# A change to a kernel

A Trainium2 kernel in raw Bass. Each change is traced through the code before it is run; then its result is given, and at the end why.

## The inputs

From the reference program:

~~~python
D_MODEL = 1024
BATCH = 1
SEQ = 1024
DEPTH = 2
GRID_W = 64
CTX_LEN = 256
N_MIXERS = 2
MIXER_MLA = 0
MIXER_CONV = 1
N_A = (DEPTH + 1) // 2
N_B = DEPTH // 2
MLA_HEADS = 8
Q_LORA = 384
KV_LORA = 128
NOPE_DIM = 128
ROPE_DIM = 64
V_DIM = 128
QK_DIM = NOPE_DIM + ROPE_DIM
ROPE_THETA = 10000.0
Q_BLOCK = 128
CONV_WIDTH = 31
FFN_DIM = 2816
FFN_CONV_WIDTH = 3
EPS = 1e-6
kernel_name = "hybrid_mla_conformer_dit_block"
_drawn_inputs = setup_inputs
def setup_inputs(seed: int = 0) -> dict:
    key = jax.random.key(seed)
    ks = iter(jax.random.split(key, 40))
    f32 = jnp.float32
    D = D_MODEL
    def nrm(shape, scale):
        return jax.random.normal(next(ks), shape, f32) * scale
    def gain(shape):
        return 1.0 + nrm(shape, 0.05)
    return {
        "x": nrm((BATCH, SEQ, D), 1.0),
        "c": nrm((BATCH, D), 1.0),
        "ctx": nrm((BATCH, CTX_LEN, D), 1.0),
        "c_ctx": nrm((D,), 1.0),
        "w_mod": nrm((DEPTH, D, 6 * D), 0.5 * D ** -0.5),
        "b_mod": nrm((DEPTH, 6 * D), 0.01),
        "g_pre_mix": gain((DEPTH, D)),
        "g_post_mix": gain((DEPTH, D)),
        "g_pre_ffn": gain((DEPTH, D)),
        "g_post_ffn": gain((DEPTH, D)),
        "mla_w_dqkv": nrm((N_A, D, Q_LORA + KV_LORA + ROPE_DIM), D ** -0.5),
        "mla_g_q": gain((N_A, Q_LORA)),
        "mla_w_uq": nrm((N_A, Q_LORA, MLA_HEADS * QK_DIM), Q_LORA ** -0.5),
        "mla_g_kv": gain((N_A, KV_LORA)),
        "mla_w_ukv": nrm((N_A, KV_LORA, MLA_HEADS * (NOPE_DIM + V_DIM)), KV_LORA ** -0.5),
        "mla_w_o": nrm((N_A, MLA_HEADS * V_DIM, D), (MLA_HEADS * V_DIM) ** -0.5),
        "cv_w_pw1": nrm((N_B, D, 2 * D), D ** -0.5),
        "cv_b_pw1": nrm((N_B, 2 * D), 0.01),
        "cv_w_dw": nrm((N_B, CONV_WIDTH, D), CONV_WIDTH ** -0.5),
        "cv_b_dw": nrm((N_B, D), 0.01),
        "cv_g_ln": gain((N_B, D)),
        "cv_b_ln": nrm((N_B, D), 0.01),
        "cv_w_pw2": nrm((N_B, D, D), D ** -0.5),
        "cv_b_pw2": nrm((N_B, D), 0.01),
        "ffn_w_up": nrm((DEPTH, D, 2 * FFN_DIM), D ** -0.5),
        "ffn_w_dw": nrm((DEPTH, FFN_CONV_WIDTH, 2 * FFN_DIM), FFN_CONV_WIDTH ** -0.5),
        "ffn_b_dw": nrm((DEPTH, 2 * FFN_DIM), 0.01),
        "ffn_w_down": nrm((DEPTH, FFN_DIM, D), FFN_DIM ** -0.5),
    }
def setup_inputs(seed=0):
    import zlib
    import numpy as np
    out = dict(_drawn_inputs(seed))
    spreads = {}
    factors = {'g_pre_mix': 3.317,
     'g_post_mix': 2.821,
     'g_post_ffn': 2.79,
     'mla_g_q': 8.0,
     'mla_g_kv': 3.296,
     'cv_b_pw1': 30.586,
     'cv_b_dw': 22.934,
     'cv_g_ln': 3.549,
     'cv_b_ln': 38.613,
     'cv_b_pw2': 28.891,
     'ffn_b_dw': 8.0}
    for name, (base, spread) in spreads.items():
        noise = np.random.default_rng([zlib.crc32(name.encode()), seed]).standard_normal(out[name].shape)
        drawn = base * np.exp(spread * noise) if base else spread * noise
        out[name] = jnp.asarray(drawn.astype(out[name].dtype))
    for name, factor in factors.items():
        out[name] = (out[name] * factor).astype(out[name].dtype)
    return out
~~~

## The kernel

This version passes the check below. Parts that the changes do not touch are left out, as marked.

~~~python
import math
from contextlib import ExitStack
import concourse.bass as bass
from concourse import mybir
P = 128
D = 1024
L = 1024
CTX = 256
KEYS = L + CTX
CB = D // P
HALF = 512
HEADS = 8
# ... lines 13 to 99 left out
    s, before = d % 8, layer * (17 if d % 8 < 4 else 16)
# ... lines 101 to 143 left out
    before = {key: max([n + 1 for n, s in enumerate(stats[:stats.index(key)]) if s[2] == key[2]], default=0) for key in stats}
# ... lines 145 to 149 left out
        self.engine, self.sem, self.n, self.term = engine, sem, 0, 0
# ... lines 151 to 163 left out
def build(nc, xT, ctxT, units, modw, vecs, ident_d, fold_d, cs_d, outT):
# ... lines 165 to 170 left out
    with ExitStack() as ctx:
# ... lines 172 to 178 left out
        S = ctx.enter_context(nc.sbuf_tensor("small", [P, NC_SMALL], F32))
        ones = ctx.enter_context(nc.sbuf_tensor("ones", [P, P], F32))
        ident = ctx.enter_context(nc.sbuf_tensor("ident", [P, P], F32))
        PS = ctx.enter_context(nc.psum_tensor("psum", [P, 8 * HALF], F32))
# ... lines 183 to 189 left out
        mm_done, mm_free = sem("mm_done"), sem("mm_free")
# ... lines 191 to 195 left out
        ctx_sq, ctx_added, kv_sq, shift_out, h_used, kr_turned, kr_folded = (
            sem("ctx_sq"), sem("ctx_added"), sem("kv_sq"), sem("shift_out"), sem("h_used"), sem("kr_turned"), sem("kr_folded"))
# ... lines 198 to 254 left out
        def bank(b, n=HALF, at=0):
# ... lines 256 to 1631 left out
        def _(pe):
# ... lines 1633 to 1638 left out
            def spin(n, b):
                for _ in range(n):
                    pe.matmul(bank(b, P), ones[:, :], ones[:, :], start=True, stop=True)
# ... lines 1642 to 1667 left out
                    mm = three(pair(par)[:, half * HALF:(half + 1) * HALF], [w(slot, p, k * P, P) for p in range(2)],
                               [h(k, p, half) for p in range(2)], k == 0, k == CB - 1)
                return mm
            def up(u, m, slot, par):
                for k in range(CB):
                    mm = up_block(u, m, slot, par, k)
                mm.then_inc(mm_done, 1)
            def first_two(u, m):
                for k in range(CB + 2):
                    if k == 6:
                        pe.wait_ge(ctx_added, 1)
                        col_sums(F_ACCX, N_B, True, True, CTX // P).then_inc(sums_out, 1)
                    if k == 8:
                        spread(CTX // P, F_RT + L, 6)
                    if k < CB:
                        pe.wait_ge(h_lo, n_h[0] + k + 1)
                        mm = up_block(u, m, slot_of(u), m % 2, k)
                        if k == CB - 1:
                            mm.then_inc(mm_done, 1)
                    if k >= 2:
                        mm = up_block(u + 1, m + 1, slot_of(u + 1), (m + 1) % 2, k - 2)
                mm.then_inc(mm_done, 1)
                n_h[0] += CB
            pe.wait_ge(const_set, 3)
            pe.sem_inc(pt_free, 4)
            pe.sem_inc(tp_lo, 2)
            pe.sem_inc(o_free, 1)
            for s in range(2):
                pe.sem_inc(o_stored[s], 16)
            pe.wait_ge(silu_c, 2)
            pe.wait_ge(small_in, 32)
            spin(16, 5)
            for k in range(CB):
                pe.wait_ge(scale_in[k // 2], 16)
                for half in range(2):
                    mm = pe.matmul(PS[0:2, half * HALF:(half + 1) * HALF], S[:, C_SC + 2 * k:C_SC + 2 * k + 2],
                                   scale_w(k)[:, half * HALF:(half + 1) * HALF], start=k == 0, stop=k == CB - 1)
            mm.then_inc(rows_done, 1)
            pe.wait_ge(row_out, 2)
            for c in range(CB):
                mm = pe.transpose(bank(6, 2, N_SCALE + 2 * c), ROWS[0:2, c * P:(c + 1) * P], ident[0:2, 0:2])
            mm.then_inc(cols_out, 1)
            spin(14, 5)
            for k in range(CB):
                if k == 2:
                    pe.wait_ge(sq_used, CB - 1)
                    col_sums(F_ACC, N_A, True, True).then_inc(sums_out, 1)
                pe.wait_ge(shift_in[k], 16)
                for half in range(2):
                    mm = pe.matmul(PS[0:2, half * HALF:(half + 1) * HALF], S[:, C_SC + 2 * k:C_SC + 2 * k + 2],
                                   shift_w(k)[:, half * HALF:(half + 1) * HALF], start=k == 0, stop=k == CB - 1)
                if k == 3:
                    spread(src=F_ACC)
            mm.then_inc(rows_done, 1)
            pe.wait_ge(row_out, 4)
            for c in range(CB):
                mm = pe.transpose(bank(6, 2, N_SHIFT + 2 * c), ROWS[0:2, c * P:(c + 1) * P], ident[0:2, 0:2])
            mm.then_inc(mod_mm, 1)
            first_two(U_DQKV, M_DQKV)
            up(2, 2, 2, 0)
            pe.wait_ge(h_lo, 2 * CB)
            pe.wait_ge(w_lo, 5)
            n_h[0] += CB
            for n in range(2):
                for k in range(CB):
                    mm = three(bank(6, CTX, n * CTX), [w(3 + n, p, k * P, P) for p in range(2)],
                               [hx(k, p) for p in range(2)], k == 0, k == CB - 1)
                mm.then_inc(mmx_done, 1)
            pe.wait_ge(sq_used, CB + 1)
            col_sums(F_ACC, N_Q, True, True).then_inc(sums_out, 1)
            for k in range(CB):
                mm = up_block(3, 3, 3, 1, k)
                if k == 3:
                    spread(src=F_SQ + L)
            mm.then_inc(mm_done, 1)
            for k in range(CB):
                up_block(4, 4, 4, 0, k).then_inc(mm_done if k == CB - 1 else h_used, 1)
                if k == 1:
                    pe.wait_ge(kv_sq, 1)
                    col_sums(F_T, N_KV, True, True, NKB).then_inc(sums_out, 1)
# ... lines 1748 to 1753 stand in the diff
                pe.matmul(bank(5, CTX), FOLD[0:ROPE, :], KRT[0:ROPE, 0:CTX], start=True, stop=True).then_inc(kr_folded, 1)
                pe.wait_ge(kr_turned, 1)
                for half in range(2):
                    mm = pe.matmul(bank(half), FOLD, KRT[:, CTX + half * HALF:CTX + (half + 1) * HALF], start=True, stop=True)
                mm.then_inc(kr_folded, 1)
            def piece(head, par, i, mods=None, first=False):
                slot = par % 2
                kind, start, width = PIECES[i]
                if i == 0:
                    pe.wait_ge(w_lo, head + (U_HEAD + 1))
                if first and i == 4:
                    pe.wait_ge(pj_free, 1)
                elif not first:
                    pe.wait_ge(pj_free, 10 * head + (i - 1))
                if mods is not None:
                    pe.wait_ge(mod_out, mods)
                out = piece_bank(i, width, first)
                if kind == "v":
                    for b in range(width // P):
                        at = start + b * P
                        mm = three(out[:, b * P:(b + 1) * P], [r(R_CKV + p * KEYS + at, P) for p in range(2)],
                                   [w(slot, p, 7 * P, P) for p in range(2)], True, True)
                elif kind == "k":
                    if isinstance(head, int) and head == 0 and i == 2:
                        pe.wait_ge(lat_lo, QLORA_B + 1)
                    mm = three(out, [w(slot, p, 6 * P, P) for p in range(2)],
                               [r(R_CKV + p * KEYS + start, width) for p in range(2)], True, True)
                else:
                    for kb in range(QLORA_B):
                        if i == 0 and isinstance(head, int) and head == 0:
                            pe.wait_ge(lat_lo, kb + 1)
                        mm = three(out, [w(slot, p, (2 * kb + (kind == "qr")) * P, P) for p in range(2)],
                                   [r(R_CQ + (p * QLORA_B + kb) * L + start, width) for p in range(2)],
                                   kb == 0, kb == QLORA_B - 1)
                mm.then_inc(pj_done, 1)
            def fold(head, i):
                kind, start, width = PIECES[i]
                if kind == "qr":
                    if i == 1 and isinstance(head, int) and head == 0:
                        pe.wait_ge(table_in, 32)
                    pe.wait_ge(pj_t, 2 * head + (start // HALF + 1))
                    pe.matmul(bank(6 + i % 2), FOLD, ROPET[start // HALF], start=True, stop=True).then_inc(fold_done, 1)
            def scores(n, par, s, head):
                if s == 0:
                    pe.wait_ge(pj_free, 10 * head + (7 if par % 2 else 5))
                if s or not (isinstance(n, int) and n == 0):
                    pe.wait_ge(s_free, 4 * n + s)
                else:
                    pe.wait_ge(lat_lo, QLORA_B + 3)
                q = (par % 2) * HALF + s * P
                for at, width in KP:
                    three(PS[:, at:at + width], [r(R_Q + p * L + q, P) for p in range(2)],
                          [r(KS[(par // 2) % 2] + p * KEYS + at, width) for p in range(2)], True, False)
                    pe.matmul(PS[:, at:at + width], r(R_Q + 2 * L + q, P), r(R_KR + KEYS + at, width), start=False, stop=False)
                    mm = pe.matmul(PS[:, at:at + width], r(R_Q + 2 * L + q, P), r(R_KR + at, width), start=False, stop=True)
                mm.then_inc(s_done, 1)
            def turn(n, par, kb):
                kbn = NKB * par + kb
                if kb == 0:
                    pe.wait_ge(p_ready, 4 * n + 4)
                pe.wait_ge(tp_lo, NKB * n + (kb + 1))
                for s in range(4):
                    mm = pe.transpose(bank(3 + kbn % 2, P, s * P), Pt(par, s)[:, kb * P:(kb + 1) * P], ident[:, :])
                mm.then_inc(tp_done, 1)
            def weigh(n, par, kb, head):
                kbn = NKB * par + kb
                pe.wait_ge(tp_lo, NKB * n + (kb + 3))
                if kb == 0:
                    pe.wait_ge(o_free, n + 1)
                    pe.wait_ge(pj_free, 10 * head + 10)
                vs, pt = VS[(par // 2) % 2] + kb * P, R_PT + (kbn % 4) * L
                mm = three(bank(5), [r(vs + p * KEYS, P) for p in range(2)], [r(pt + p * HALF, HALF) for p in range(2)],
                           kb == 0, kb == NKB - 1)
                mm.then_inc(pt_free, 1)
            def step(n, par, i, scored=True, turned=True, weighed=True):
                for s in range(4):
                    turns = list(TURNS[s]) if turned else []
                    mods = None
                    if scored:
                        scores(n, par, s, 2 * i + par // 2)
# ... lines 1834 to 1884 left out
                    for q in range(4):
                        mm = pe.matmul(bank(STAT, 1, at + q), tile[:, q * P:(q + 1) * P], ones[:, 0:1], start=n + q == 0,
                                       stop=n + 1 == len(tiles) and q == 3)
                mm.then_inc(stat_sums, 1)
            def stat_spread(out, src=DIAG):
                n_rt[0] += 1
                pe.wait_ge(stat_diag, n_rt[0])
                pe.matmul(out, ones[:, :], f(src, HALF), start=True, stop=True).then_inc(stat_rt, 1)
            def group_done(mm):
                n_mm[0] += 1
                return mm.then_inc(mm_done, 1)
            def unit_block(out, at, k, xs):
                return three(out, unit(at)[k], xs, k == 0, k == CB - 1)
            def halves(half):
                return lambda k: [h(k, p, half) for p in range(2)]
            def next_halves(half):
                return lambda k: [next_h(k, p, half) for p in range(2)]
            def mixer(b, w0, m0):
                x = halves(0)
                assert n_mm[0] == m0
                if b == 0:
                    for units, blocks in (((0, 1), range(CB - 1)), ((2, 3), range(CB - 1)), ((0, 1, 2, 3), (CB - 1,))):
                        for k in blocks:
                            pe.wait_ge(h_lo, n_h[0] + k + 1)
                            for n in units:
                                pe.wait_ge(w_lo, w0 + n + 1)
                                mm = unit_block(bank(2 * n), mixer_at(n), k, x(k))
                                if k == CB - 1:
                                    group_done(mm)
                else:
                    for k in range(CB):
                        pe.wait_ge(t_lo, T_BASE["ln", 0] + k + 1)
                        for n in range(4):
                            if k == 0:
                                pe.wait_ge(w_lo, w0 + n + 1)
                            mm = unit_block(bank(2 * n), mixer_at(n), k, x(k))
                            if k == CB - 1:
                                group_done(mm)
                        if k in (1, 4, 5, 6):
                            ln_sums(1, max(k - 3, 0))
                for n in range(4, CB):
                    pe.wait_ge(w_lo, w0 + n + 1)
                    if b and n == 4:
                        stat_spread(bank(1))
                    elif not b or n >= 6:
                        pe.wait_ge(y_out, 16 * b + n - 3)
                    for k in range(CB):
                        mm = unit_block(mixer_bank(b, 0, n), mixer_at(n), k, x(k))
                    group_done(mm)
                if b:
                    pe.wait_ge(t_lo, T_BASE["ln", 1] + CB)
                x = halves(1)
                for n in range(CB):
                    pe.wait_ge(y_out, 16 * b + n + 5)
                    for k in range(CB):
                        mm = unit_block(bank(2 * (n % 4)), mixer_at(n), k, x(k))
                        if n == 0 and k == 3:
                            stat_cols(b, 0, "y")
                        if n == 1 and k == 0:
                            stat_spread(RT_POST)
                        if n == 5 and k == 2:
                            stat_cols(b, 0, "x")
                        if n == 5 and k == 6:
                            stat_spread(RT_PRE)
                    group_done(mm)
            def prologue(b, w0, ats, first, second, evacuated):
                for q in range(4):
                    pe.wait_ge(w_lo, w0 + q + 1)
                    pe.wait_ge(y_out, 16 * b + CB + evacuated + q)
                    for k in range(CB):
                        if q == 0:
                            pe.wait_ge(t_lo, T_BASE[b, 0] + k + 1)
                        mm = unit_block(bank(2 * q), ats[q], k, first(k))
                        if q == 0 and k == 2:
                            pe.wait_ge(y_out, 16 * b + 2 * CB)
                            stat_cols(b, 1, "y")
                        if q == 0 and k == 5:
                            stat_spread(RT_POST)
                        if q == 3 and k == 3:
                            stat_cols(b, 1, "x")
# ... lines 1965 to 1970 stand in the diff
                        mm = unit_block(bank(2 * q + 1), ats[q], k, second(k))
                        if k == CB - 1:
                            group_done(mm)
                for k in range(CB):
                    mm = unit_block(bank(7), ats[3], k, second(k))
                group_done(mm)
            def ffn(layer, b):
                j0, m0, w0 = FB * layer, MAIN * layer, W_FFN[layer]
                assert n_mm[0] == M_FFN[layer]
                prologue(b - 1, w0, [R_W + q * 2 * L for q in range(4)], halves(0), halves(1), 5)
                for q in (4, 5):
                    pe.wait_ge(w_lo, w0 + q + 1)
                    pe.wait_ge(tap_v if q == 5 else tap_g, j0 + 1)
                    for half in range(2):
                        for k in range(CB):
                            mm = unit_block(bank(2 * (q - 4) + half), R_W + (q - 4) * 2 * L, k, halves(half)(k))
                        group_done(mm)
                b11, b21, b22 = [[[h(k + 4 * low, p, half) for p in range(2)] for k in range(4)] for low, half in ((0, 0), (1, 0), (1, 1))]
                t1, t2, t3, t4 = [[[T(t, k, p) for p in range(2)] for k in range(4)] for t in range(1, 5)]
                operands = [b11, t2, t1, t3, b21, b22, t4]
                for p in range(MAIN):
                    m, bk = m0 + p, BANKS[p % 2]
                    for i, (_, _, which) in enumerate(PRODUCTS):
                        pe.wait_ge(w_lo, w0 + 6 + 7 * p + i + 1)
                        if p == 0:
                            if i in (0, 1, 2):
                                pe.wait_ge(tap_g if i == 0 else tap_v, j0 + 2)
                            if i in (1, 2, 3, 6):
                                pe.wait_ge(b_lo, 16 * layer + {1: 8, 2: 4, 3: 12, 6: 16}[i])
                        elif p == 1 and i < 3:
                            pe.wait_ge(tap_g if i == 0 else tap_v, j0 + 3)
                        elif i == 0:
                            pe.wait_ge(s1_out, 5 * (m - 1))
                        elif i == 1:
                            pe.wait_ge(c_new, 2 * (m - 1))
                        elif i == 2:
                            pe.wait_ge(c_new, 2 * (m - 1) - 1)
                        if i in (3, 4, 5, 6):
                            pe.wait_ge(s1_out, 5 * m + {3: 2, 4: 1, 5: 3, 6: 4}[i])
                        start = i < 3
                        for k in range(4):
                            mm = three(bank(bk[which]), half_unit(op_slot(p, i))[k], operands[i][k], start and k == 0, k == 3, True)
                        group_done(mm)
                def down(turn, j, c):
                    i = FB * turn + j
                    if c == 0:
                        pe.wait_ge(w_lo, w0 + 139 + i + 1)
                        if turn % 2 == 0:
                            pe.wait_ge(g_lo, 2 * FB * layer + FB * (turn // 2) + j + 1)
                    return three(bank(2 * c + turn % 2), half_unit(dn_slot(i))[c], [g_at(j, p) for p in range(2)], j == 0, j == FB - 1)
                for turn in range(4):
                    assert n_mm[0] == dn_at(layer, turn)
                    for j in range(FB - 4):
                        for c in range(4):
                            if j == 0:
                                if turn == 0 and c == 1:
                                    pe.wait_ge(c_new, 2 * (m0 + MAIN) - 3)
                                if turn == 0 and c == 3:
                                    pe.wait_ge(c_new, 2 * (m0 + MAIN) - 1)
                                if turn == 1 and c == 0:
                                    pe.wait_ge(s1_out, 5 * (m0 + MAIN))
                                    pe.wait_ge(c_new, 2 * (m0 + MAIN))
                                if turn == 2:
                                    pe.wait_ge(y_out, 16 * b + c + 1)
                                if turn == 3:
                                    if c == 0:
                                        if b == 1:
                                            pe.wait_ge(t_new, T_BASE[1, 0] + CB)
                                        else:
                                            pe.wait_ge(x_new, 16 * b + CB)
                            mm = down(turn, j, c)
                        group_done(mm)
                        if turn == 2:
                            if j == 2:
                                pe.wait_ge(y_out, 16 * b + CB)
                                stat_cols(b, 0, "y")
                            if j == 4:
                                stat_spread(RT_POST)
                            if j == 15 and b == 1:
                                stat_cols(b, 0, "x")
                            if j == 17 and b == 1:
                                stat_spread(RT_PRE)
                    for c in range(4):
                        for j in range(FB - 4, FB):
                            mm = down(turn, j, c)
                            if c == 3 or j == FB - 1:
                                group_done(mm)
            def ln_sums(half, j):
                if j == 0:
                    n_stat[0] += 1
                at = 8 * (n_stat[0] % 2)
                n = SQ_INDEX["ln", half, "x", 2 * j + 1]
                pe.wait_ge(sq_pair, CB // 2 * half + j + 1)
# ... lines 2064 to 2069 stand in the diff
            prologue(1, W_PW1, [R_W + q * 2 * L for q in range(4)], next_halves(0), next_halves(1), 1)
            def conv(i):
                pe.wait_ge(u_ready, max(i, 1) + 1)
                if i >= 2:
                    pe.wait_ge(conv_free, i - 1)
                pe.wait_ge(diag_in, sum(map(pe_taps, range(i + 1))))
                n = pe_taps(i)
                for t in range(n):
                    j = HALF_TAPS - n + t
                    mm = pe.matmul(conv_out(i), tap_diag(i, t), UV[i % 2][:, j:j + HALF], start=t == 0, stop=t == n - 1)
                mm.then_inc(conv_done, 1)
            def conv_odd():
                pe.wait_ge(odd_in, HALF_TAPS - 1)
                for j in range(HALF_TAPS - 1):
                    mm = pe.matmul(ODD_SUM, odd_diag(j), UO[(CB - 1) % 2][:, j:j + HALF], start=j == 0, stop=j == HALF_TAPS - 2)
                mm.then_inc(odd_done, 1)
            for i in range(1, CB):
                if i + 1 < CB:
                    for q in (2 * i + 2, 2 * i + 3):
                        pe.wait_ge(w_lo, W_PW1 + q + 1)
                        if q % 2:
                            pe.wait_ge(sig_ready, 1 if i == 1 else i + 1)
                        elif i == 2:
                            pe.wait_ge(sig_ready, 2)
                        else:
                            pe.wait_ge(u_ready, i)
                        out = 2 if q % 2 else 6 * ((i + 1) % 2)
                        for half in range(2):
                            x = next_halves(half)
                            for k in range(CB):
                                mm = unit_block(bank(out + half), R_W + q % 4 * 2 * L, k, x(k))
                        group_done(mm)
                conv(i - 1)
            conv(CB - 1)
            conv_odd()
            assert n_mm[0] == M_PW2
            pe.wait_ge(conv_sum, 1)
            for half in range(2):
                pe.matmul(mean(half), ones[:, :], f(CONV_SUM + half * HALF, HALF), start=True, stop=False)
            pe.wait_ge(conv_free, CB)
            for half in range(2):
                pe.matmul(mean(half), ones[:, :], A_half(CB - 1, half), start=False, stop=True).then_inc(mean_out, 1)
            spin(6, 5)
            for j in range(4):
                ln_sums(0, j)
                spin(3, 5)
            stat_spread(bank(7))
# ... lines 2117 to 2124 stand in the diff
    pos = np.arange(L)
    inv = (np.float32(10000.0) ** (-np.arange(quarter, dtype=np.float32) / np.float32(quarter))).astype(np.float32)
    rows = (pos // GRID_W).astype(np.float32)[:, None] * inv
    cols = (pos % GRID_W).astype(np.float32)[:, None] * inv
    angle = np.concatenate([rows, rows, cols, cols], axis=-1).T
    sign = np.tile(np.repeat(np.array([-1.0, 1.0], np.float32), quarter), 2)[:, None]
    return np.cos(angle).astype(np.float32), (np.sin(angle) * sign).astype(np.float32)
def up_units(np, w):
    n = w.shape[1] // P
    return np.ascontiguousarray(w.reshape(CB, P, n, P).transpose(2, 1, 0, 3)).reshape(n, P, D)
def pack_units(np, i):
    swap = np.arange(ROPE).reshape(2, 2, ROPE // 4)[:, ::-1].reshape(-1)
    dqkv = i["mla_w_dqkv"][0]
    kr = dqkv[:, 512:576]
    stream = [up_units(np, dqkv[:, :512]), up_units(np, np.concatenate([kr, kr[:, swap]], 1))]
    uq = i["mla_w_uq"][0].reshape(QLORA_B, P, HEADS, 192)
    ukv = i["mla_w_ukv"][0].reshape(P, HEADS, 256)
    for hd in range(HEADS):
        q = uq[:, :, hd]
        q = np.concatenate([q, q[:, :, 128:][:, :, swap]], -1).transpose(1, 0, 2).reshape(P, 768)
        stream.append(np.concatenate([q, ukv[:, hd]], -1)[None])
    stream.append(up_units(np, i["mla_w_o"][0]))
    def ffn(layer):
        ups, downs = up_units(np, i["ffn_w_up"][layer]), i["ffn_w_down"][layer].reshape(FB, P, D)
        out = np.stack([ups[:FB], ups[FB:]], 1).reshape(2 * FB, P, D)
        return np.concatenate([out, downs])
    pw1 = up_units(np, i["cv_w_pw1"][0]).reshape(2, CB, P, D).transpose(1, 0, 2, 3).reshape(2 * CB, P, D)
    stream += [ffn(0), pw1, up_units(np, i["cv_w_pw2"][0]), ffn(1)]
    return np.concatenate(stream)
def pack_vectors(np, i):
    def cols(a):
        return np.asarray(a).reshape(-1, P).T
    names = ["g_pre_mix", "g_post_mix", "g_pre_ffn", "g_post_ffn", "mla_g_q", "mla_g_kv", "cv_b_pw1", "cv_w_dw",
             "cv_b_dw", "cv_g_ln", "cv_b_ln", "cv_b_pw2", "ffn_w_dw", "ffn_b_dw"]
    v = np.concatenate([cols(i["c"]), cols(i["c_ctx"]), cols(i["b_mod"])] + [cols(i[n]) for n in names], 1)
    assert v.shape == (P, NV)
    return np.ascontiguousarray(v)
def kernel(**inputs):
    import concourse.bacc as bacc
    import numpy as np
    from concourse.bass_utils import run_bass_kernel_spmd
    i = {name: np.asarray(a) for name, a in inputs.items()}
    cos, sin = rope_tables(np)
    arrays = {
        "x_t": np.ascontiguousarray(i["x"][0].T).reshape(CB, P, L),
        "ctx_t": np.ascontiguousarray(i["ctx"][0].T).reshape(CB, P, CTX),
        "units": pack_units(np, i),
        "mod_w": np.ascontiguousarray(i["w_mod"].reshape(2, CB, P, 6, D).transpose(0, 3, 1, 2, 4)).reshape(12, CB, P, D),
        "vectors_in": pack_vectors(np, i),
        "identity": np.eye(P, dtype=np.float32),
        "fold": np.tile(np.eye(ROPE, dtype=np.float32), (2, 2)),
        "cos_sin": np.concatenate([cos, sin]),
    }
    nc = bacc.Bacc("TRN2", target_bir_lowering=False, num_devices=1, dynamic_dma_scratch_size=8192)
    args = [nc.dram_tensor(n, a.shape, mybir.dt.float32, kind="ExternalInput").ap() for n, a in arrays.items()]
    out = nc.dram_tensor("out_t", (CB, P, L), mybir.dt.float32, kind="ExternalOutput").ap()
    build(nc, *args, out)
    got = run_bass_kernel_spmd(nc, [arrays], core_ids=[0]).results[0]["out_t"]
    return np.ascontiguousarray(got.reshape(D, L).T)[None]
~~~

## The check

Each version is built for the chip and then run in the instruction-level simulator with its race detector on. The run must end, and the outputs must be finite and agree with the reference within bounds. A version can fail by a data race, a semaphore race, a deadlock, NaN or inf, wrong values, a read of memory that it has not written, or a refusal by the build. The simulator fills memory that was never written with NaN and refuses most reads of bytes that still belong to an earlier tile. The race detector takes semaphore waits and drains, with what follows from them, as order. Queue order serves between TensorE's matmuls and transposes, except in the row-tile case below; on another engine it does not order a compute instruction's write after an earlier compute instruction's read, whatever the distance. It also counts as data races, when nothing orders them, two engines on one PSUM bank and 32-partition quadrant, reads included; two matmuls from different row tiles of one tiling mode into one bank and quadrant; and two Pool instructions in which different Q7 cores both read or both write the same 16 partitions, the cores being counted from each operand's start partition. A wait on an engine's compute instruction covers its earlier compute instructions. Most reads of SBUF or PSUM bytes last written under another tensor's name are refused, padding included.

## Change 1, to the kernel above

~~~diff
--- before.py
+++ after.py
@@ -1748,6 +1748,7 @@
                 if k == 4:
                     spread(NKB, b=2)
             def key_fold():
+                spin(4, 0)
                 pe.wait_ge(table_in, 32)
                 pe.wait_ge(latent_in, 2)
                 pe.wait_ge(lat_scaled, QLORA_B)
@@ -1965,6 +1966,7 @@
                         if q == 3 and k == 5:
                             stat_spread(RT_PRE)
                     group_done(mm)
+                spin(6, 5)
                 for k in range(CB):
                     pe.wait_ge(t_lo, T_BASE[b, 1] + k + 1)
                     for q in range(3):
@@ -2064,6 +2066,7 @@
                 for q in range(4):
                     mm = pe.matmul(bank(STAT, 1, at + q), ring(n)[:, q * P:(q + 1) * P], ones[:, 0:1], start=j + q == 0, stop=j + q == 6)
                 mm.then_inc(stat_sums if j == 3 else sq_one, 1)
+            spin(10, 1)
             mixer(0, W_WO, M_WO)
             ffn(0, 1)
             assert n_mm[0] == M_PW1
@@ -2117,8 +2120,10 @@
             spin(8, 5)
             mixer(2, W_PW2, M_PW2)
             ffn(1, 3)
+            spin(8, 0)
             pe.wait_ge(y_out, 16 * 4)
             stat_cols(3, 1, "y")
+            spin(4, 0)
             stat_spread(RT_POST)
 def rope_tables(np):
     quarter = ROPE // 4
~~~

### Trace

1. The hunks in order:
   - `key_fold` gains `spin(4, 0)` ahead of its four waits: bank 0, columns 0 to 127.
   - `prologue` gains `spin(6, 5)` between its two halves: bank 5.
   - `spin(10, 1)` goes before `mixer(0, W_WO, M_WO)`: bank 1.
   - At the end, `spin(8, 0)` goes before `pe.wait_ge(y_out, 16 * 4)`, and `spin(4, 0)` between `stat_cols` and `stat_spread`: bank 0.
   - No semaphore changes.

2. What does a spin do? `pe.matmul(bank(b, P), ones[:, :], ones[:, :], start=True, stop=True)` overwrites 128 columns on all partitions. It carries no wait and no increment, so counts hold and no deadlock can come from it. `ones` is fp32 [128,128] and already serves `spin(16, 5)`, so operands are legal and written. The Trainium skill's PSUM page says a start matmul clears the written-bits of the whole bank in its quadrants, and that TensorE against a reader in one bank and quadrant collides even at different columns. The question at each site is whether bank b is fully consumed.

3. `spin(6, 5)` in `prologue`. The first loop writes banks 0, 2, 4, 6, the second banks 1, 3, 5, then bank 7. At q=0, k=2 the wait `y_out, 16 * b + 2 * CB` covers all evacuations of the block, bank 5 included. Could bank 5 hold `RT_PRE`, just spread at q=3, k=5? The old second loop writes bank 5 at k=0 after only `t_lo` of `T_BASE[b, 1] + 1`. If `RT_PRE` is still read for k=1 to 7, it cannot be there, and bank 7, written last, fits. `STAT` and `RT_POST` feed `stat_diag`, which `stat_spread` awaits. Their definitions are left out. This closes as far as printed.

4. `spin(10, 1)`. `scores` writes `PS[:, at:at + width]` over KEYS=1280 columns, so banks 0, 1 and half of 2. The final `turn` waits `p_ready` at `4 * n + 4`, and the probabilities come from those scores, so their readers have finished. Turns use banks 3 and 4, `weigh` bank 5, folds 6 and 7. Bank 1 is closed by `p_ready`, the increment itself being in left-out code.

5. `spin(4, 0)` in `key_fold`. The last projection is `up_block(4, 4, 4, 0, k)`, par 0, unit 4, the rotary key (columns 512 to 575 and their swap in `pack_units`). Which banks is `pair(0)`? During this block `spread(NKB, b=2)` writes bank 2, so `pair(0)` does not contain bank 2; context uses bank 6. Banks 0 and 1 for par 0 and 2 and 3 for par 1 fit, the latter read before `kv_sq`. The definition of `pair` is left out.

6. Then unit 4 ends with `mm_done` at k=7, and another engine must read bank 0 to fill `KRT[:, CTX:]`. The old code reuses bank 0 only after `pe.wait_ge(kr_turned, 1)`, behind `latent_in` and `lat_scaled`. The spin stands ahead of all of them. Does an earlier wait cover that read? Within unit 4 the only PE wait is `kv_sq` at k=1, before the result exists. The call site is left out. A preceding `piece(0, ...)` would wait on `lat_lo`, and the wait on `lat_scaled` to QLORA_B would then largely repeat it. Unless a left-out wait covers that read, the spin overwrites columns 0 to 127 of bank 0 against an unordered reader.

7. `spin(8, 0)` after `ffn(1, 3)`. `down` writes `bank(2 * c + turn % 2)`, so turn 2, c=0 fills bank 0; its evacuation is `y_out` 48+9=57. Turn 3 writes banks 1, 3, 5, 7 and waits `x_new` at 48+8, which concerns the first half, plus `w_lo`. No printed `y_out` wait reaches 57 before the spin; the next line waits for 64. `w_lo` could imply it if its engine also evacuates bank 0 earlier in its program, which is left out. The suspicion stays open.

8. The last `spin(4, 0)` follows `y_out` 64, so bank 0 has been drained by then. `stat_cols` uses `STAT`; that bank matters only if it were 0, and during turn 2 `stat_cols` runs while bank 0 accumulates, so it is not 0. This closes.

9. Ranking: the `key_fold` spin is met first, an unguarded write to bank 0 moved ahead of the waits that guarded that bank; the end spin before `y_out` 64 is a second of the same kind. Both rest partly on left-out lines. A data race on PSUM bank 0 is the forecast, ahead of wrong values from the same overwrite.

Verdict before the run: it fails with a data race (chance of passing: 36 in 100).

### Result

The version failed with a data race.

~~~text
PsumBankConflict: PSUM bank conflict (core 0): PE WRITE(psum) and the earlier DVE READ(psum) both use PSUM bank 0, partitions 0-31, and nothing orders them: the earlier instruction is DVE instruction #81 and engine PE is only synchronized with DVE instructions through #79.
Prior Instruction I-7261 : DVE TensorTensor wait:S[mm_done]>=5 out=[dt.float32@low_set+4608:[[15872, 128], [1, 1024]]] in=[dt.float32@psum_set:[[4096, 128], [1, 1024]], dt.float32@low_set+13824:[[15872, 128], [1, 1024]]] op=AluOpType.mult  update:S[kr_turned]++1
Current Instruction I-11775 :  PE Matmult out=[dt.float32@psum_set:[[4096, 128], [1, 128]]] in=[dt.float32@ones_set:[[128, 128], [1, 128]], dt.float32@ones_set:[[128, 128], [1, 128]]] start_tensor_calc=True stop_tensor_calc=True tile_size=(128, 128) tile_position=(0, 0) 
~~~

## Trying a fix

Step 6 found this: PE I-11775 is the `key_fold` spin into bank 0, while DVE #81 (I-7261) reads banks 0 and 1; PE knows DVE only through #79. Its `kr_turned` increment must precede the spin. Step 7's spin likewise lacks `y_out` 57.

~~~diff
--- before.py
+++ after.py
@@ -1749,5 +1749,4 @@
                     spread(NKB, b=2)
             def key_fold():
-                spin(4, 0)
                 pe.wait_ge(table_in, 32)
                 pe.wait_ge(latent_in, 2)
@@ -1755,4 +1754,5 @@
                 pe.matmul(bank(5, CTX), FOLD[0:ROPE, :], KRT[0:ROPE, 0:CTX], start=True, stop=True).then_inc(kr_folded, 1)
                 pe.wait_ge(kr_turned, 1)
+                spin(4, 0)
                 for half in range(2):
                     mm = pe.matmul(bank(half), FOLD, KRT[:, CTX + half * HALF:CTX + (half + 1) * HALF], start=True, stop=True)
@@ -2121,4 +2121,5 @@
             mixer(2, W_PW2, M_PW2)
             ffn(1, 3)
+            pe.wait_ge(y_out, 16 * 3 + CB + 1)
             spin(8, 0)
             pe.wait_ge(y_out, 16 * 4)
~~~

The wait on `kr_turned` orders the named DVE read before the first spin, and the old fold matmuls overwrite its columns next. The second spin now waits for 48 + 8 + 1 = 57, the formula by which `prologue` reuses bank 0 after `ffn(0, 1)`. No count changes, and 57 lies below the following wait for 64. The remaining risk is the spins in banks 5 and 1, whose readers are partly left out; `RT_PRE` likely lies in bank 7. Chance of passing: 85 in 100.

The patched version passed the check.

The run confirms that the `key_fold` spin behind `kr_turned` cures the reported race; the patched version was not run on a chip. That spin no longer fills the function's waits. "Step 7's spin likewise lacks `y_out` 57" guesses at left-out lines: no printed wait names 57 there, but no run showed a fault. The added wait repeats `prologue`'s order and may be more than needed; no run tested it alone.

## Why change 1 failed

The deciding rule is in the message and in the Trainium skill's PSUM page: a TensorE write and a VectorE read of one bank and quadrant need an order. Before the change, `pe.wait_ge(kr_turned, 1)` stood ahead of the matmuls into `bank(half)` and supplied it.

A chip would be exposed too: the PSUM page says colliding readers mostly get wrong data with status 1004, and a spin landing before the read replaces the data with sums of ones. Whether the two overlap on a chip was not run.

The trace in hindsight. The forecast was right, and step 6 decided it: the spin stands ahead of `kr_turned` while bank 0 still has a reader. The message confirms the guess in step 5 that the result lies in banks 0 and 1, since the read spans 1024 columns from offset 0. Step 6 argued from the left-out call site; the message settles the missing order, not the exact call site. Its sentence that `kv_sq` is the only PE wait within unit 4 holds for the printed lines alone, because the bodies of `col_sums` and `spread` and part of `up_block` are left out.

Step 7's doubt about `spin(8, 0)` before `y_out` 64 was not settled by the patched version, because it adds a wait for 57 there. Step 9's "a second of the same kind" went further than step 7 allowed, and no run bears it out. Steps 3 and 4 rested partly on left-out definitions and increments, and the patched version keeps those spins and passes.

To carry over. When a dummy matmul is added to a TensorE stream, find the last access that another engine makes to its PSUM bank in the same quadrants, and check that a wait ahead of the dummy orders that access. It may be a wait on that instruction's own increment, on that of a later compute instruction of the same engine, or on anything else that follows from the access.
